# A change to a kernel

A Trainium2 kernel in Tile. Each change is traced through the code before it is run; then its result is given, and at the end why.

## The inputs

From the reference program:

~~~python
D_MODEL = 1024
BATCH = 1
SEQ = 1024
DEPTH = 1
D_S5 = 512
S5_GROUP = 16
S5_GROUPS = D_S5 // S5_GROUP
S5_STATE = 64
D_HY = 512
HY_ORDER = 2
HY_SHORT = 3
HY_BANDS = 16
HY_EMB = 1 + 2 * HY_BANDS
HY_HIDDEN = 64
HY_FAST_DECAY = math.log(1e-2) / 0.3
HY_SLOW_DECAY = math.log(1e-2) / 1.5
N_DIRS = 2
N_BRANCH = 2
D_FF = -(-8 * D_MODEL // (3 * 256)) * 256
D_IN = D_S5 + (HY_ORDER + 1) * D_HY + N_BRANCH * D_MODEL
EPS = 1e-6
kernel_name = "hybrid_s5_hyena_gated_encoder_block"
~~~

The reference program's inputs, by name, type and shape:

~~~text
x: float32 [1, 1024, 1024]
c: float32 [1, 1024]
ada_w: float32 [1, 1024, 6144]
ada_b: float32 [1, 6144]
norm1_g: float32 [1, 1024]
norm2_g: float32 [1, 1024]
w_in: float32 [1, 1024, 4096]
s5_lam_re: float32 [1, 2, 32, 64]
s5_lam_im: float32 [1, 2, 32, 64]
s5_log_step: float32 [1, 2, 32]
s5_b_re: float32 [1, 2, 32, 64, 16]
s5_b_im: float32 [1, 2, 32, 64, 16]
s5_c_re: float32 [1, 2, 32, 16, 64]
s5_c_im: float32 [1, 2, 32, 16, 64]
s5_d: float32 [1, 512]
s5_glu_w: float32 [1, 512, 512]
s5_glu_b: float32 [1, 512]
hy_conv_w: float32 [1, 3, 1536]
hy_conv_b: float32 [1, 1536]
hy_ffn_w1: float32 [1, 33, 64]
hy_ffn_b1: float32 [1, 64]
hy_ffn_w2: float32 [1, 64, 64]
hy_ffn_b2: float32 [1, 64]
hy_ffn_w3: float32 [1, 64, 2048]
hy_ffn_b3: float32 [1, 2048]
hy_freq: float32 [1, 64]
hy_decay: float32 [1, 2048]
hy_bias: float32 [1, 2, 512]
w_branch_a: float32 [1, 512, 1024]
w_branch_b: float32 [1, 512, 1024]
w_out: float32 [1, 1024, 1024]
ffn_w_gu: float32 [1, 1024, 5632]
ffn_w_down: float32 [1, 2816, 1024]
final_g: float32 [1024]
~~~

## The kernel

This version passes the check below. Parts that the changes do not touch are left out, as marked.

~~~python
from contextlib import ExitStack
import numpy as np
import concourse.bass as bass
import concourse.tile as tile
from concourse import mybir
F32 = mybir.dt.float32
F32R = mybir.dt.float32r
I32 = mybir.dt.int32
ACTF = mybir.ActivationFunctionType
ALU = mybir.AluOpType
PSUM = bass.MemoryType.PSUM
DRAM = bass.MemoryType.DRAM
L = 1024
P = 128
MAGIC = 12582912.0
TWO_PI = 6.283185307179586
# ... lines 17 to 19 left out
def _round12(a):
    a32 = np.asarray(a, np.float32)
    b = a32.view(np.uint32).astype(np.uint64)
    lsb = (b >> 12) & 1
    b = ((b + 0x7FF + lsb) >> 12) << 12
    return b.astype(np.uint32).view(np.float32)
def _split_const(a):
    hi = _round12(a)
    return hi, _round12(np.asarray(a, np.float64) - hi.astype(np.float64))
def _slot_times():
    j = np.arange(P)
# ... lines 31 to 35 left out
def make_constants():
# ... lines 37 to 42 left out
    t = np.arange(P)[:, None]
    q = np.arange(P)[None, :]
# ... lines 45 to 49 left out
    k = np.arange(256)
    delta = pi * (2 * n + 1) / 2048
    phi = pi * (2 * n[:, None] + 1) / 512
    rot = np.stack([np.cos(phi * k), np.sin(phi * np.where(k == 0, 256, k))]) * np.cos(delta)[:, None]
    tiles = lambda a: a.reshape(2, 2, P, 256).transpose(2, 0, 1, 3).reshape(P, -1)
    dft = np.concatenate([tiles(rot), dct4(256), d2, a1, s2, s4, d2.T, s2.T, tiles(rot.transpose(0, 2, 1))], axis=1)
    hi, lo = _split_const(dft[:, :A5T_OFF])
    m = [2 * k[:P], (2 * k[:P] - 1) % 512, 2 * k[P:], 2 * k[P:] - 1]
    k = [2 * i + 1 for i in m]
    s = [(-1.0) ** i for i in m]
    m = np.concatenate(ts[:2])
    k += [2 * (2 * m[i * P:(i + 1) * P] + 1) for i in range(2)]
    s += [(-1.0) ** m[i * P:(i + 1) * P] for i in range(2)]
    k += [4 * (2 * np.arange(P) + 1), 8 * np.arange(P)]
    s += [np.ones(P), np.ones(P)]
    ph = pi * np.array(k) / 2048
    s = np.array(s)
    c1 = np.cos(ph) / 1024
    s1 = s * np.sin(ph) / 1024
    c2 = c1.copy()
    c1[7, 0] = 1.0 / 2048
    c2[7, 0] = 0.0
    c1b, s1b = c1[7].copy(), s1[7].copy()
    c1b[0], s1b[0] = 0.0, 1.0 / 2048
    tab = np.zeros((P, 64))
    tab[:, 0:8] = c1.T
    tab[:, 8:16] = s1.T
    tab[:, 16:24] = -c2.T
    tab[:, 24], tab[:, 25] = c1b, s1b
    t01 = np.arange(L + 1, dtype=np.float32) / np.float32(1023)
    for i in range(8):
        tab[:, 26 + i] = -t01[ts[i]]
        tab[:, 34 + i] = -t01[ts[i] + 1]
    tab[:, T_ROUND:T_ROUND + 2] = -1.0
    tab[65, T_ROUND] = tab[1, T_ROUND + 1] = 0.0
    tab[:, T_TAN:T_TAN + 2] = np.tan(delta).reshape(2, P).T
    tab[:, T_NTAN:T_NTAN + 2] = -tab[:, T_TAN:T_TAN + 2]
    tab[1:, T_E] = 1.0
    slot = np.concatenate(ts)
    bands = np.linspace(1e-4, 15, 16, dtype=np.float32)
    feats = np.zeros((33, 2 * L), np.float32)
    for s_ in range(2):
        tt = (slot + s_).astype(np.float32)
        ang = (np.float32(2.0 * np.pi) * tt[:, None] * bands[None, :] / np.float32(L)).astype(np.float32)
        feats[0, s_ * L:(s_ + 1) * L] = tt / np.float32(1023)
        feats[1:17, s_ * L:(s_ + 1) * L] = np.cos(ang).T
        feats[17:33, s_ * L:(s_ + 1) * L] = np.sin(ang).T
    return {
        "c_ident": np.eye(P, dtype=np.float32),
        "c_dft": dft.astype(np.float32),
        "c_dft_hi": hi.astype(np.float32),
# ... lines 101 to 107 stand in the diff
def bc(ap):
    return ap.bitcast(F32)
def split(E, src, hi, lo, lo_eng=None):
    E.nc.scalar.copy(hi, src)
    (lo_eng or E.nc.vector).tensor_tensor(out=lo, in0=src, in1=bc(hi), op=ALU.subtract)
def mm3(E, out, lhs, rhs, start, stop, shared=False):
    n = len(lhs)
    for i in range(n):
        (lh, ll), (rh, rl) = lhs[i], rhs[i]
        first, last = start and i == 0, stop and i == n - 1
        E.nc.tensor.matmul(out=out, lhsT=lh, rhs=rh, start=first, stop=False, skip_group_check=shared)
        E.nc.tensor.matmul(out=out, lhsT=lh, rhs=rl, start=False, stop=False, skip_group_check=shared)
        E.nc.tensor.matmul(out=out, lhsT=ll, rhs=rh, start=False, stop=last, skip_group_check=shared)
def rooms(pool, suffix=""):
    at = pool if callable(pool) else lambda tag: pool
    return lambda tag, shape, name=None, dt=F32, bufs=1: \
        at(tag + suffix).tile(shape, dt, tag=tag + suffix, name=name or tag, bufs=bufs)
def col(ap, i):
    return ap[:, i:i + 1]
def sin_reduced(E, pool, out, a, n):
    nc = E.nc
    k = E.cv.tile([P, n], F32, tag="hk", name="sin_k", bufs=2)
    nc.vector.tensor_scalar(out=k, in0=a, scalar1=1.0 / TWO_PI, scalar2=MAGIC, op0=ALU.mult, op1=ALU.add)
    nc.vector.tensor_scalar(out=k, in0=k, scalar1=MAGIC, scalar2=None, op0=ALU.subtract)
    for c in (C_HI, C_MID, C_LO):
        nc.vector.scalar_tensor_tensor(out=a, in0=k, scalar=-c, in1=a, op0=ALU.mult, op1=ALU.add)
    nc.scalar.activation(out=out, in_=a, func=ACTF.Sin)
def emit_mlp(E, fp, ps):
    nc = E.nc
    feat, w1, w2 = E.mlp_in
    fb = fp.tile([P, 2], F32, name="fb")
    freq = col(E.pf, PF_FR)
    nc.vector.tensor_scalar(out=fb, in0=E.pf[:, PF_FB:PF_FB + 2], scalar1=freq, scalar2=None, op0=ALU.mult)
    for t in range(2):
        c = slice(512 * t, 512 * t + 512)
        h = None
        for layer in range(2):
            a = fp.tile([P, 512], F32, tag="sin_a", name="sin_a", bufs=2)
            pt = ps.tile([P, 512], F32, tag="hps", name="hps", bufs=2)
            if layer == 0:
                for s in range(2):
                    nc.tensor.matmul(out=pt[64 * s:64 * s + 64], lhsT=w1,
                                     rhs=feat[:, s * L + 512 * t:s * L + 512 * t + 512], start=True, stop=True)
            else:
# ... lines 152 to 155 left out
        for s in range(2):
            r, z = slice(64 * s, 64 * s + 64), slice(64 - 64 * s, 128 - 64 * s)
            for out in (E.hid, E.hid1):
                nc.scalar.copy(out[r, s, c], h[r])
            nc.vector.tensor_tensor(out=E.hid[z, s, c], in0=h[r], in1=bc(E.hid[r, s, c]), op=ALU.subtract)
            nc.scalar.copy(E.hid1[z, s, c], E.ones[z, 0:1].to_broadcast([64, 512]))
def emit_filters(E):
    nc, d = E.nc, E.d
    sp = lambda: ps.tile([P, 2, 256], F32, tag="sp", name="sp", bufs=3)
    with ExitStack() as ctx:
        fp = ctx.enter_context(E.tc.tile_pool(name="flt", bufs=1, reuse_waits="tile"))
        ps = ctx.enter_context(E.tc.tile_pool(name="flt_ps", bufs=2, space=PSUM, reuse_waits="tile"))
        for o in range(2):
            for hf in range(2):
# ... lines 170 to 175 left out
                for s in range(2):
# ... lines 177 to 180 left out
                    nc.sync.dma_start(out=w3[z.start:z.start + 2, s], in_=d["hy_ffn_b3"][:, c].to_broadcast([2, 256]))
# ... lines 182 to 184 left out
                nc.sync.dma_start(out=dec, in_=src.to_broadcast([P, 2, 256]))
# ... lines 186 to 189 left out
                nc.scalar.copy(w3h, wd)
                nc.scalar.copy(w3r, w3)
# ... lines 192 to 194 left out
                nc.scalar.activation(out=dec, in_=dec, func=ACTF.Abs)
                ET = fp.tile([P, 8, 256], F32, tag="E", name="ET")
                OT = fp.tile([P, 8, 256], F32, tag="O", name="OT")
                for i in range(8):
# ... lines 199 to 204 left out
                    for s in range(2):
                        nc.scalar.activation(out=ex[:, s], in_=dec[:, s], func=ACTF.Exp,
                                             scale=col(E.tab, 26 + 8 * s + i))
# ... lines 208 to 216 left out
                for ft in (7, 6, 4, 5, 0, 1, 2, 3):
                    if ft >= 4:
                        pt = spectrum(E, sp, ft, parts)
                    elif ft % 2 == 0:
                        both = fp.tile([P, 2, 2, 256], F32, tag="ze", name="both")
                        spectrum_odd(E, sp, ft // 2, parts, [both[:, 0], both[:, 1]])
# ... lines 223 to 227 left out
                    for j in range(nk):
                        nc.scalar.activation(out=kt[:, j], in_=pt[:, 0], func=ACTF.Copy,
                                             scale=col(E.tab, combos[j][0]))
# ... lines 231 to 234 left out
def fold(E, room, Tc, Ts):
    nc = E.nc
    V, GP = nc.vector, nc.gpsimd
    one = Ts is Tc
# ... lines 239 to 243 left out
    def put(s, i, src, eng):
        if one:
            parts[s].append((src,))
        else:
            split(E, src, *parts[s][i], eng)
    def butterflies(T):
        ze = room("ze", [P, 4, 256])
        V.tensor_tensor(out=ze, in0=T[:, 0:4], in1=T[:, 7:3:-1], op=ALU.add)
        zo = T[:, 0:4]
        V.tensor_tensor(out=zo, in0=zo, in1=T[:, 7:3:-1], op=ALU.subtract)
        return ze, zo
    def even_c(ze, w):
        q = room("fq", [P, 2, 256])
        V.tensor_tensor(out=q, in0=ze[:, 0:2], in1=ze[:, 3:1:-1], op=ALU.add)
        V.tensor_tensor(out=w[:, 0:2], in0=ze[:, 0:2], in1=ze[:, 3:1:-1], op=ALU.subtract)
        GP.tensor_tensor(out=w[:, 2], in0=q[:, 0], in1=q[:, 1], op=ALU.subtract)
        GP.tensor_tensor(out=w[:, 3], in0=q[:, 0], in1=q[:, 1], op=ALU.add)
        put("even", 0, w, GP)
    def even_s(zo, w):
        q = room("fq", [P, 2, 256])
        V.tensor_tensor(out=q, in0=zo[:, 0:2], in1=zo[:, 3:1:-1], op=ALU.subtract)
        V.tensor_tensor(out=w[:, 1::-1], in0=zo[:, 0:2], in1=zo[:, 3:1:-1], op=ALU.add)
        GP.tensor_tensor(out=w[:, 2], in0=q[:, 0], in1=q[:, 1], op=ALU.add)
        GP.tensor_tensor(out=w[:, 3], in0=q[:, 0], in1=q[:, 1], op=ALU.subtract)
        put("even", 1, w, GP)
    def odd(i, z, w):
        if one:
# ... lines 271 to 273 left out
            GP.tensor_tensor(out=w[:, 0:2], in0=w[:, 0:2], in1=z[:, 0:2], op=ALU.add)
            GP.tensor_tensor(out=w[:, 2:4], in0=w[:, 2:4], in1=z[:, 3:1:-1], op=ALU.add)
# ... lines 276 to 297 left out
def transform(E, out, offs, rhs, start, stop, shared=False):
# ... lines 299 to 304 left out
        E.nc.tensor.matmul(out=out, lhsT=c32(E, offs[i]), rhs=rhs[i][0], start=start and i == 0,
                           stop=stop and i == n - 1, skip_group_check=shared)
def spectrum(E, sp, ft, parts):
    out = sp()
# ... lines 309 to 316 left out
def butterfly(E, out, a, b, special, eng):
# ... lines 318 to 322 left out
    else:
        for o, op in zip(out, (ALU.add, ALU.subtract)):
            eng.tensor_tensor(out=o, in0=a, in1=b, op=op)
def spectrum_odd(E, sp, k, parts, out):
    for m in range(2):
        pt = sp()
# ... lines 329 to 331 left out
        if m == 0:
            E.nc.scalar.copy(out[1], pt)
        else:
            butterfly(E, out, out[1], pt, k == 0, E.nc.vector)
def combine_even(E, room, inv, product):
# ... lines 337 to 341 left out
        bank = inv("EA")
# ... lines 343 to 347 left out
    nc.scalar.copy(m4, banks[1])
    m3 = room("t2", [P, 2, 256], "m3", bufs=2)
    nc.scalar.copy(m3, banks[0])
    G = [room("g", [P, 2, 256], "G", bufs=4) for _ in range(2)]
    nc.gpsimd.tensor_tensor(out=G[0], in0=m3, in1=m4, op=ALU.add)
    TT(out=G[1], in0=m3, in1=m4, op=ALU.subtract)
# ... lines 354 to 356 left out
        for bank, i in ((EC, 0), (ES, 1)):
# ... lines 358 to 362 left out
    for n in range(2):
        TT(out=ce[:, n], in0=EC[:, n], in1=G[n][:, 0], op=ALU.add)
        TT(out=ce[:, 3 - n], in0=G[n][:, 0], in1=EC[:, n], op=ALU.subtract)
        TT(out=so[:, 2 * n], in0=ES[:, 1 - n], in1=G[n][:, 1], op=ALU.add)
        TT(out=so[:, 3 - 2 * n], in0=ES[:, 1 - n], in1=G[n][:, 1], op=ALU.subtract)
    return ce, so
def combine_odd(E, room, inv, g, ce, so, y):
    V = E.nc.vector
    for i, z in enumerate((so, ce[:, 3::-1])):
        U, W = inv("U"), inv("W")
        for m, bank in enumerate((U, W)):
# ... lines 374 to 376 left out
        for out, own, other, t in ((z[:, 0:2], U, W, T_NTAN), (z[:, 3:1:-1], W, U, T_TAN)):
# ... lines 378 to 383 left out
    V.tensor_tensor(out=y[:, 0:4], in0=ce, in1=so, op=ALU.add)
    E.nc.gpsimd.tensor_tensor(out=y[:, 7:3:-1], in0=ce, in1=so, op=ALU.subtract)
def times_filter(E, room, X, o, hf, ft):
# ... lines 387 to 390 left out
    nc.vector.tensor_tensor(out=t2, in0=X[:, ::-1], in1=kt[:, 1:2].to_broadcast([P, 2, 256]), op=ALU.mult)
# ... lines 392 to 396 left out
    else:
        nc.vector.tensor_tensor(out=X, in0=X, in1=kt[:, 0:1].to_broadcast([P, 2, 256]), op=ALU.mult)
# ... lines 399 to 402 left out
def long_conv(E, room, inv, sp, T, o, hf, out):
    parts = fold(E, room, T, T)
    yield
    def even(ft):
        X = room("t1", [P, 2, 256], "X", bufs=2)
        E.nc.scalar.copy(X, spectrum(E, sp, ft, parts))
# ... lines 409 to 411 left out
    for k in range(2):
        X = [room("t1", [P, 2, 256], "X", bufs=2) for _ in range(2)]
        spectrum_odd(E, sp, k, parts, X)
# ... lines 415 to 422 left out
def hyena_half(E, room, ps, hf):
    nc = E.nc
    slots = lambda name: room("T", [P, 8, 256], name)
    inv = lambda name: ps.tile([P, 2, 256], F32, tag=f"inv{hf}", name=name, bufs=2)
    sp = lambda name="sp": ps.tile([P, 2, 256], F32, tag=f"sp{hf}", name=name)
    T, x1 = slots("T"), room("x", [P, 8, 256], "x1")
    nc.sync.dma_start(out=T, in_=E.vT[hf])
    nc.sync.dma_start(out=x1, in_=E.x1T[hf])
    y = yield from long_conv(E, room, inv, sp, T, 0, hf, lambda: slots("y"))
# ... lines 432 to 437 left out
    y = yield from long_conv(E, room, inv, sp, y, 1, hf, lambda: slots("yy"))
    for th in range(2):
        for c in range(2):
            pt = (inv if c or th else sp)("yT").rearrange("p a (b q) -> p (a b) q", q=P)
# ... lines 442 to 449 left out
def side_by_side(*gens):
    out, left = {}, dict(enumerate(gens))
# ... lines 452 to 460 left out
def emit_hyena(E, fill):
    nc, d = E.nc, E.d
    with ExitStack() as ctx:
        hp = [ctx.enter_context(E.tc.tile_pool(name=f"hy{i}", bufs=1, reuse_waits="tile")) for i in range(3)]
        where = {t: i for i, tags in enumerate(HY_ROOMS) for t in tags}
        room = [rooms(lambda tag: hp[where.get(tag, 2)], str(hf)) for hf in range(2)]
        ps = ctx.enter_context(E.tc.tile_pool(name="hy_ps", bufs=1, space=PSUM, reuse_waits="tile"))
        E.c32 = E.dft.tile([P, A5T_OFF], F32, tag="hi", name="c32")
        E.c32t = E.dft.tile([P, NCONST - A5T_OFF], F32, tag="lo", name="c32t")
# ... lines 470 to 472 left out
        at = E.tc.cur_priority
# ... lines 474 to 487 left out
def cmul(E, pool, out, a, b, shape, tag, eng=None, conj=False):
    eng = eng or E.nc.vector
    for k, op in enumerate((ALU.add, ALU.subtract) if conj else (ALU.subtract, ALU.add)):
        t = [pool.tile(shape, F32, tag=f"{tag}{i}", name=f"{tag}{i}") for i in range(2)]
        pairs = ((a[0], b[0]), (a[1], b[1])) if k == 0 else ((a[1], b[0]), (a[0], b[1]))
        for i in range(2):
            eng.tensor_tensor(out=t[i], in0=pairs[i][0], in1=pairs[i][1], op=ALU.mult)
        eng.tensor_tensor(out=out[k], in0=t[0], in1=t[1], op=op)
def s5_params(E, op, sp, ps):
    nc, d = E.nc, E.d
    V = nc.vector
    G = 32
    n = [0]
    scr = sp.tile([P, 56, G], F32, name="s5scr")
# ... lines 502 to 506 left out
        V.tensor_scalar(out=out, in0=a, scalar1=s1, scalar2=s2, op0=op0, op1=op1 or ALU.bypass)
# ... lines 508 to 510 left out
        V.tensor_tensor(out=out, in0=a, in1=b, op=op)
# ... lines 512 to 514 left out
        V.scalar_tensor_tensor(out=out, in0=a, scalar=s, in1=b, op0=op0, op1=op1)
# ... lines 516 to 522 left out
    def exp_parts(x):
# ... lines 524 to 531 left out
        tt(q, r, ALU.add, out=q)
        ts(k, 127.0, 8388608.0, ALU.add, ALU.mult, out=k)
        ki = sp.tile([P, G], I32, tag="ki", name="ki")
# ... lines 535 to 538 left out
    def load_t(name):
        raw = sp.tile([G, P], F32, tag="raw", name="raw", bufs=2)
        for s in range(2):
            nc.sync.dma_start(out=raw[:, 64 * s:64 * s + 64], in_=d[name][0, s])
        pt = ps.tile([P, G], F32, tag="tt", name="ptr", bufs=2)
        nc.tensor.transpose(pt, raw, E.ident[0:G, 0:G])
        o = new()
        nc.scalar.copy(o, pt)
# ... lines 547 to 549 left out
    for s in range(2):
        nc.sync.dma_start(out=ls[64 * s:64 * s + 64], in_=d["s5_log_step"][0, s:s + 1].to_broadcast([64, G]))
    sc, e = exp_parts(ls)
    step = tt(sc, e)
    tt(step, sc, ALU.add, out=step)
# ... lines 555 to 558 left out
    tt(em1, sc, ALU.add, out=em1)
# ... lines 560 to 568 left out
    stt(s, 1.0, h, ALU.add, ALU.mult, out=s)
# ... lines 570 to 576 left out
    num = tt(em1, m2, ALU.subtract)
    den = tt(lre, lre)
    t = tt(lim, lim)
    tt(den, t, ALU.add, out=den)
    V.reciprocal(den, den)
    cre, cim = new(), new()
    tt(num, lre, out=cre)
    tt(aim, lim, out=t)
    tt(cre, t, ALU.add, out=cre)
    tt(cre, den, out=cre)
    tt(aim, lre, out=cim)
    tt(num, lim, out=t)
    tt(cim, t, ALU.subtract, out=cim)
    tt(cim, den, out=cim)
    r8 = tt(mag, mag)
    tt(r8, r8, out=r8)
    tt(r8, r8, out=r8)
    w = ts(th, 1.0 / TWO_PI, 1536.0, ALU.mult, ALU.add)
    ts(w, 1536.0, op0=ALU.subtract, out=w)
    for c in (C_HI, C_MID, C_LO):
        stt(w, -c, th, out=th)
    wl = ts(th, 1.0 / TWO_PI)
    u8 = (ts(tt(s, s), -2.0, 1.0, ALU.mult, ALU.add), stt(s, 2.0, cc, ALU.mult, ALU.mult))
    for _ in range(3):
        sq = (new(), new())
        cmul(E, sp, sq, u8, u8, [P, G], "u8t")
        u8 = sq
    pw = [sp.tile([P, 9, G], F32, name=f"pw{i}") for i in range(2)]
    V.memset(pw[0][:, 0], 1.0)
    V.memset(pw[1][:, 0], 0.0)
    for i, a in enumerate((are, aim)):
        V.tensor_copy(pw[i][:, 1], a)
    for m in (1, 2, 4):
        b = [pw[i][:, m:m + 1].to_broadcast([P, m, G]) for i in range(2)]
        cmul(E, sp, [pw[i][:, m + 1:2 * m + 1] for i in range(2)], [pw[i][:, 1:m + 1] for i in range(2)], b,
             [P, m, G], f"pwt{m}_")
    ec = [op.tile([P, 9, G], F32, name=f"ec{i}") for i in range(2)]
    eb = [op.tile([P, 8, G], F32, name=f"eb{i}") for i in range(2)]
    f, b = slice(0, 64), slice(64, 128)
    ebt = [sp.tile([P, 8, G], F32, name=f"ebt{i}") for i in range(2)]
    for i in range(2):
        nc.scalar.copy(ec[i][f], pw[i][f])
        nc.scalar.copy(ec[i][b, 0], pw[i][b, 0])
        nc.scalar.copy(ec[i][b, 1:9], pw[i][b, 8:0:-1])
# ... lines 621 to 630 stand in the diff
    f, b = slice(0, 64), slice(64, 128)
    with ExitStack() as ctx:
        op = ctx.enter_context(E.tc.tile_pool(name="s5k", bufs=1, reuse_waits="tile"))
        ps = ctx.enter_context(E.tc.tile_pool(name="s5_ps", bufs=1, space=PSUM, reuse_waits="tile"))
        cs = op.tile([P, 8], F32, name="cs2")
        nc.scalar.activation(out=cs, in_=E.pf[:, PF_C:PF_C + 8], func=ACTF.Silu)
        nc.vector.tensor_copy(E.cs, cs)
# ... lines 638 to 644 stand in the diff
        V.memset(halfpi, float(np.pi / 2))
        dcol = op.tile([64, 8], F32, name="dcol")
        nc.sync.dma_start(out=dcol, in_=d["s5_d"][0].rearrange("(q r) -> r q", r=64))
        diag = op.tile([64, 16], F32, name="diag")
        V.tensor_copy(diag, E.ident[0:64, 0:16])
        for g in range(1, 4):
            V.tensor_tensor(out=diag, in0=diag, in1=E.ident[0:64, 16 * g:16 * g + 16], op=ALU.add)
        bz = [op.tile([P, 640], F32, name=f"bz{k}") for k in range(2)]
        W = P + 2
        xs = [op.tile([P, 4, W], F32, name=f"xs{k}") for k in range(2)]
        rd = op.tile([P, 4, W], F32, name="rd")
        for t in bz + xs + [rd]:
            GP.memset(t, 0.0)
        T = lambda tag, shape=None, bufs=1: sp.tile(shape or [P, 4, P], F32, tag=tag, name=tag, bufs=bufs)
# ... lines 659 to 671 stand in the diff
            pt = ps.tile([P, 2, 64], F32, tag="tt", name="tc", bufs=2)
            for i in range(2):
                nc.tensor.transpose(pt[:, i], craw[i], E.ident[0:64, 0:64])
            ct = T("ct", [P, 2, 64])
            nct = T("nct", [P, 2, 64])
            nc.scalar.copy(ct, pt)
            nc.scalar.mul(nct, pt, -1.0)
            cv = lambda ap, i: ap[:, i].rearrange("p (g c) -> p g c", g=4)
            CC = [T(f"cc{i}", [P, 4, 9, 16], 2) for i in range(2)]
            sh = [P, 4, 9, 16]
            for k, (c_, sgn) in enumerate(((ct, ALU.subtract), (nct, ALU.add))):
                tmp = [T(f"rt{i}", sh) for i in range(2)]
# ... lines 684 to 691 stand in the diff
            for i in range(2):
                pt = ps.tile([P, 4, P], F32, tag="tt", name="tt", bufs=2)
                for g in range(4):
                    nc.tensor.transpose(pt[:, g], Bw[i][:, g].rearrange("p t c -> p (t c)"), E.ident)
                bt = T(f"BT{i}")
                nc.scalar.copy(bt, pt)
                BT.append(bt)
            for k in range(2):
                for s in range(2):
                    r = slice(64 * s, 64 * s + 64)
                    o = bz[k][r, 64 * s:64 * s + 576].rearrange("p (q x) -> p q x", x=144)[:, :, 0:16]
                    nc.scalar.copy(o, Bb[k][r])
            kp = ps.tile([P, 9, 16], F32, tag="tt", name="kp", bufs=2)
            for g in range(4):
                for k in range(2):
                    nc.tensor.matmul(out=kp, lhsT=bz[k][:, P * g:P * g + P], rhs=CC[k][:, g],
                                     start=(g == 0 and k == 0), stop=(g == 3 and k == 1))
            Kt = T("Kt", [P, 9, 16])
            kb = T("kb", [64, 16])
            nc.scalar.copy(Kt, kp)
            nc.scalar.copy(kb, kp[b, 0])
            V.scalar_tensor_tensor(out=kb, in0=diag, scalar=dcol[:, q:q + 1], in1=kb, op0=ALU.mult, op1=ALU.add)
            V.tensor_tensor(out=Kt[f, 0], in0=kp[f, 0], in1=kb, op=ALU.add)
            line = E.klines[gs].rearrange("g c x -> (g c) x")
            nc.sync.dma_start(out=line[:, 112:240], in_=Kt[f, 0:8].rearrange("p i c -> p (i c)"))
            nc.sync.dma_start(out=line[:, 0:112], in_=Kt[b, 2:9].rearrange("p i c -> p (i c)"))
            D = T("D", bufs=2)
            for t in range(8):
                nc.sync.dma_start(out=D[16 * t:16 * t + 16],
                                  in_=E.klines[gs, :, 16 * (7 - t):16 * (7 - t) + P].rearrange("g c x -> c g x"))
            U = T("U", bufs=2)
            nc.sync.dma_start(out=U, in_=E.uS[gs].rearrange("g t c j -> (t c) g j"))
            J = lambda ap: ap[:, gs].unsqueeze(2).to_broadcast([P, 4, P])
            ph, kk, co, si = T("ph"), T("phk"), T("cos"), T("sin")
            for g in range(4):
                nc.scalar.activation(out=ph[:, g], in_=j8[:, 0], func=ACTF.Copy, scale=col(wh, 4 * q + g))
            V.tensor_scalar(out=kk, in0=ph, scalar1=MAGIC, scalar2=None, op0=ALU.add)
            V.scalar_tensor_tensor(out=ph, in0=kk, scalar=MAGIC, in1=ph, op0=ALU.subtract, op1=ALU.subtract)
            for g in range(4):
                V.scalar_tensor_tensor(out=ph[:, g], in0=j8[:, 0], scalar=col(wl, 4 * q + g), in1=ph[:, g],
                                       op0=ALU.mult, op1=ALU.subtract)
            nc.scalar.activation(out=kk, in_=ph, func=ACTF.Abs)
# ... lines 734 to 747 stand in the diff
                V.tensor_tensor(out=p[0], in0=bu[i], in1=co, op=ALU.mult)
                V.tensor_tensor(out=p[1], in0=bu[1 - i], in1=si, op=ALU.mult)
                V.tensor_tensor(out=xs[i][:, :, 1:P + 1], in0=p[0], in1=p[1], op=sgn)
            S = [T(f"S{i}", [P, 4, W]) for i in range(2)]
            fl = lambda ap: ap.rearrange("p g j -> p (g j)")
# ... lines 753 to 768 stand in the diff
                    nc.tensor.matmul(out=yp[:, g], lhsT=CC[k][:, g, 1:9].rearrange("p i c -> p (i c)"), rhs=M[k][:, g],
                                     start=k == 0, stop=False)
                nc.tensor.matmul(out=yp[:, g], lhsT=D[:, g], rhs=U[:, g], start=False, stop=True)
            z = T("z")
            nc.scalar.copy(z, yp)
            nc.sync.dma_start(out=E.zS[q // 2][4 * (q % 2):4 * (q % 2) + 4].rearrange("g t c j -> (t c) g j"), in_=z)
def emit_consts(E, cp):
    nc, d = E.nc, E.d
    E.ident = cp.tile([P, P], F32, name="ident")
    nc.sync.dma_start(out=E.ident, in_=d["c_ident"])
    E.ones = cp.tile([P, P], F32, name="ones")
    nc.vector.memset(E.ones, 1.0)
def emit_dft(E, cp):
    nc, d = E.nc, E.d
    E.tab = cp.tile([P, 64], F32, name="tab")
    nc.sync.dma_start(out=E.tab, in_=d["c_tab"])
    E.dft_hi, E.dft_lo = (E.dft.tile([P, A5T_OFF], F32R, tag=n, name="dft_" + n) for n in ("hi", "lo"))
    nc.gpsimd.dma_start(out=E.dft_hi, in_=d["c_dft_hi"])
    nc.gpsimd.dma_start(out=E.dft_lo, in_=d["c_dft_lo"])
PK_ADA, PK_N1, PK_N2, PK_GB, PK_CW, PK_CB = 0, 48, 56, 64, 68, 104
PF_C, PF_FB, PF_FR = 0, 8, 10
def load_setup(E, fp):
    nc, d = E.nc, E.d
    first = fp.tile([11, P], F32, name="first")
    rows = E.wp.tile([P, P], F32, tag="wf", name="rows", bufs=2)
    nc.vector.memset(rows, 0.0)
    nc.sync.dma_start(out=first[PF_C:PF_C + 8], in_=d["c"].rearrange("a (r p) -> (a r) p", p=P))
    for off, name in ((PF_FB, "hy_ffn_b1"), (PF_FB + 1, "hy_ffn_b2"), (PF_FR, "hy_freq")):
        nc.sync.dma_start(out=first[off:off + 1].rearrange("a (s c) -> a s c", s=2),
                          in_=d[name].unsqueeze(1).to_broadcast([1, 2, 64]))
    for off, n, name in ((PK_ADA, 48, "ada_b"), (PK_N1, 8, "norm1_g"), (PK_N2, 8, "norm2_g"), (PK_GB, 4, "s5_glu_b"),
                         (PK_CB, 12, "hy_conv_b")):
        nc.gpsimd.dma_start(out=rows[off:off + n], in_=d[name].rearrange("a (r p) -> (a r) p", p=P))
    nc.gpsimd.dma_start(out=rows[PK_CW:PK_CW + 36], in_=d["hy_conv_w"][0].rearrange("k (r p) -> (k r) p", p=P))
    feat = fp.tile([33, 2 * L], F32, name="feat")
    w1 = fp.tile([33, 64], F32, name="w1")
    w2 = fp.tile([P, P], F32, name="w2")
    nc.sync.dma_start(out=w1, in_=d["hy_ffn_w1"][0])
    nc.sync.dma_start(out=feat, in_=d["c_feat"])
    nc.vector.memset(w2, 0.0)
    for s in range(2):
        r = slice(64 * s, 64 * s + 64)
        nc.sync.dma_start(out=w2[r, r], in_=d["hy_ffn_w2"][0])
    E.rows, E.mlp_in = (first, rows), (feat, w1, w2)
def emit_setup(E, cp):
    nc = E.nc
    E.pf, E.pk = (cp.tile([P, n], F32, name=f"pk{n}") for n in (11, P))
    for rows, out in zip(E.rows, (E.pf, E.pk)):
        n = rows.shape[0]
        pt = E.mm.tile([P, n], F32, tag="mm", name="pkp")
        nc.tensor.transpose(pt, rows, E.ident[0:n, 0:n])
        nc.vector.tensor_copy(out, pt)
    E.cs = cp.tile([P, 8], F32, name="cs")
    nc.scalar.activation(out=E.cs, in_=E.pf[:, PF_C:PF_C + 8], func=ACTF.Silu)
    E.mod = cp.tile([P, 4, 8], F32, name="mod")
# ... lines 824 to 849 left out
def emit_ada_end(E, psum, chunks, room):
    nc = E.nc
    for n, q in enumerate(chunks):
# ... lines 853 to 862 left out
def mod_columns(E, q, acc, psum, out, gain=None):
    nc = E.nc
    pt = psum.tile([P, 8], F32, tag="mm", name="modp")
# ... lines 866 to 870 left out
def sum_sq(E, x, junk, out):
    E.nc.scalar.activation(out=junk, in_=x, func=ACTF.Square, accum_out=out)
def inv_rms(E, ss, n=1):
    nc = E.nc
    V = nc.vector
    v, r, w = (ss[:, i * n:i * n + n] for i in range(3))
    V.tensor_scalar(out=v, in0=v, scalar1=1.0 / L, scalar2=1e-6, op0=ALU.mult, op1=ALU.add)
    nc.scalar.activation(out=r, in_=v, func=ACTF.Sqrt)
    V.reciprocal(r, r)
    V.scalar_tensor_tensor(out=w, in0=r, scalar=-0.5, in1=r, op0=ALU.mult, op1=ALU.mult)
    V.tensor_tensor(out=w, in0=w, in1=v, op=ALU.mult)
    V.scalar_tensor_tensor(out=r, in0=w, scalar=1.5, in1=r, op0=ALU.add, op1=ALU.mult)
    return r
def normalised_T(E, psum, tag, xs, dg, k):
    pt = psum.tile([P, 4, P], F32, tag=tag, name="xT")
    for i in range(4):
        E.nc.tensor.matmul(out=pt[:, i], lhsT=xs[i][:, P * k:P * k + P], rhs=dg[:, i], start=True, stop=True)
# ... lines 888 to 891 left out
        E.nc.vector.tensor_scalar(out=dg[:, i], in0=E.ident, scalar1=col(r, i), scalar2=None, op0=ALU.mult)
    return dg
def load_w(E, ap, kt=8, cols=P, tile=None):
# ... lines 895 to 897 left out
    h, l = (tile(i, [P, kt, cols]) if tile else E.wp.tile([P, kt, cols], F32R, tag=t, name=t, bufs=2)
            for i, t in enumerate(("wh", "wl")))
# ... lines 900 to 904 left out
def load_ada1(E, ap, n):
# ... lines 906 to 908 left out
        E.nc.sync.dma_start(out=w, in_=src)
# ... lines 910 to 915 left out
    for i, t in enumerate(w):
        E.nc.sync.dma_start(out=t, in_=src[:, m * i:m * i + m])
    return lambda k: w[k // m][:, k % m]
def emit_mod1(E, ap, ps, blocks):
    nc = E.nc
    V = nc.vector
    acc = ap.tile([P, L], F32, name="shacc")
    row = ap.tile([1, L], F32, name="scrow")
    for n, c in enumerate(ADA1):
# ... lines 925 to 937 left out
        else:
# ... lines 939 to 941 left out
            nc.scalar.copy(row[:, r], pt)
    pt = ps.tile([P, 16], F32, tag="mcol", name="mcol")
# ... lines 944 to 947 left out
    V.tensor_tensor(out=E.mod[:, 0:2].rearrange("p a b -> p (a b)"), in0=pt, in1=E.pk[:, PK_ADA:PK_ADA + 16], op=ALU.add)
    V.scalar_tensor_tensor(out=E.mod[:, 1], in0=E.mod[:, 1], scalar=1.0, in1=E.pk[:, PK_N1:PK_N1 + 8],
                           op0=ALU.add, op1=ALU.mult)
# ... lines 951 to 958 left out
        E.nc.sync.dma_start(out=x, in_=E.d["x"][0, P * t:P * t + P])
# ... lines 960 to 965 left out
def emit_norm1(E):
    nc = E.nc
    for th in range(2):
        xs = E.x8[4 * th:4 * th + 4]
        dg = diagonals(E, E.wp, "wl", E.r1[th])
        for k in range(8):
            pt = normalised_T(E, E.mm, "mm", xs, dg, k)
            h = E.cv.tile([P, 512], F32, tag="hk", name="hk", bufs=2)
            scale, shift = col(E.mod[:, 1], k), col(E.mod[:, 0], k)
            if k % 2:
                nc.scalar.activation(out=h, in_=pt, func=ACTF.Identity, scale=scale, bias=shift)
            else:
                nc.vector.tensor_scalar(out=h, in0=pt, scalar1=scale, scalar2=shift, op0=ALU.mult, op1=ALU.add)
# ... lines 979 to 986 left out
def proj(E, c, halves=(0, 1)):
    w = load_w(E, E.d["w_in"][0, :, P * c:P * c + P])
    for th in halves:
        pt = E.mm.tile([P, 512], F32, tag="mm", name="pj")
# ... lines 991 to 993 left out
def emit_conv(E, ct):
    nc = E.nc
    V = nc.vector
# ... lines 997 to 999 left out
    for r, pt in proj(E, 4 + ct):
        nc.scalar.copy(u[:, r], pt)
        nc.scalar.activation(out=a[:, r], in_=pt, func=ACTF.Identity, scale=w[1], bias=col(E.pk, PK_CB + ct))
    pt = u
    M, A = ALU.mult, ALU.add
    V.scalar_tensor_tensor(out=a[:, 1:L], in0=pt[:, 0:L - 1], scalar=w[0], in1=a[:, 1:L], op0=M, op1=A)
    if ct >= 8:
        V.scalar_tensor_tensor(out=a[:, 0:L - 1], in0=pt[:, 1:L], scalar=w[2], in1=a[:, 0:L - 1], op0=M, op1=A)
# ... lines 1008 to 1011 left out
    V.scalar_tensor_tensor(out=s[:, :, 0], in0=u4[:, :, 1:P + 1], scalar=w[2], in1=a4[:, :, 0:P], op0=M, op1=A)
    V.scalar_tensor_tensor(out=s[:, :, 1, P - 1:0:-1], in0=u4[:, :, P + 1:256], scalar=w[2], in1=a4[:, :, P:255],
                           op0=M, op1=A)
    V.scalar_tensor_tensor(out=s[:, 0:3, 1, 0], in0=u4[:, 1:4, 0], scalar=w[2], in1=a4[:, 0:3, 255], op0=M, op1=A)
    V.tensor_copy(s[:, 3, 1, 0:1], a[:, L - 1:L])
    E.turn.append((ct, s))
def emit_turn(E):
    nc = E.nc
    for ct, s in E.turn:
        dst = (E.vT if ct < 4 else E.x1T)[(ct % 4) // 2]
        o = P * (ct % 2)
        for g in (0, 4):
# ... lines 1024 to 1027 left out
            nc.scalar.copy(tt, tp)
            nc.sync.dma_start(out=dst[:, g:g + 4, o:o + P], in_=tt)
    E.turn = []
def emit_u(E, ct):
    u = E.cv.tile([P, 8, P], F32, tag="cv", name="us", bufs=3)
    for r, pt in proj(E, ct):
        E.nc.scalar.copy(u[:, :, r.start // 8:r.stop // 8], pt.rearrange("p (j t) -> p t j", t=8))
    for g in range(8):
        E.nc.sync.dma_start(out=E.uS[8 * ct + g].rearrange("t c j -> c t j"), in_=u[16 * g:16 * g + 16])
GATES_A = 12
def emit_gates_a(E):
    for c in range(16):
# ... lines 1040 to 1042 left out
        for r, pt in proj(E, 16 + c, halves):
            E.nc.scalar.activation(out=g[:, r], in_=pt, func=ACTF.Tanh, scale=0.5)
        E.nc.sync.dma_start(out=E.gates[c, :, r0], in_=g[:, r0])
def emit_gates_b(E, psum):
    nc = E.nc
    for c in range(GATES_A, 16):
        w = load_w(E, E.d["w_in"][0, :, 2048 + P * c:2048 + P * c + P])
        pt = psum.tile([P, 512], F32, tag="mm", name="gp")
        dense(E, pt, w, lambda k: E.hT[k, 0], 8)
        g = E.gp.tile([P, 512], F32, tag="g", name="g", bufs=4)
        nc.scalar.activation(out=g, in_=pt, func=ACTF.Tanh, scale=0.5)
        nc.sync.dma_start(out=E.gates[c, :, 0:512], in_=g)
def emit_glu(E):
    nc, d = E.nc, E.d
    V = nc.vector
    hb = E.cp.tile([P, 4], F32, name="hb")
    V.tensor_scalar(out=hb, in0=E.pk[:, PK_GB:PK_GB + 4], scalar1=0.5, scalar2=None, op0=ALU.mult)
    nat = lambda ap: ap.rearrange("p (j t) -> p t j", t=8)
    with E.tc.tile_pool(name="glu", bufs=1, reuse_waits="tile") as zp:
        zf = []
        zh, zl = ([zp.tile([P, L], F32R, name=f"z{n}{i}") for i in range(4)] for n in "hl")
        for i in range(4):
# ... lines 1065 to 1067 left out
            nc.scalar.activation(out=f, in_=f, func=ACTF.Gelu_apprx_tanh)
            nc.scalar.copy(nat(zh[i]), f)
            V.tensor_tensor(out=nat(zl[i]), in0=f, in1=nat(bc(zh[i])), op=ALU.subtract)
            zf.append(f)
        for c in range(4):
            w = load_w(E, d["s5_glu_w"][0, :, P * c:P * c + P], 4)
            sg = E.cv.tile([P, L], F32, tag="cv", name="sg", bufs=3)
            for th in range(2):
# ... lines 1076 to 1078 left out
                nc.scalar.activation(out=sg[:, r], in_=pt, func=ACTF.Tanh, bias=col(hb, c), scale=0.5)
# ... lines 1080 to 1087 left out
    return E.h0.tile([P, 512], F32R, tag=t, name="z" + t)
# ... lines 1089 to 1114 left out
    V = nc.vector
# ... lines 1116 to 1118 left out
    with E.tc.tile_pool(name="brb", bufs=1, reuse_waits="tile") as zp:
# ... lines 1120 to 1135 left out
def norm2_rows(E, pool, ps, tag, sq):
    nc = E.nc
    ss = E.cp.tile([P, 12], F32, name="ss2")
    nc.vector.tensor_reduce(out=ss[:, 0:4], in_=sq, op=ALU.add, axis=mybir.AxisListType.X)
# ... lines 1140 to 1143 left out
    pt = ps.tile([P, 512], F32, tag=tag, name="rrow")
    nc.tensor.matmul(out=pt, lhsT=E.ones, rhs=dg.rearrange("p a b -> p (a b)"), start=True, stop=True)
    row = pool("rrow", [P, 512])
    nc.scalar.copy(row, pt)
    return row
def norm2(E, out, xs, k, row, ps, tag):
    nc = E.nc
    pt = ps.tile([P, 4, P], F32, tag=tag, name="xT2")
    for i in range(4):
        nc.tensor.transpose(pt[:, i], xs[i][:, P * k:P * k + P], E.ident)
    pt = pt.rearrange("p a b -> p (a b)")
    scale, shift = (col(E.mod[:, i], k) for i in (3, 2))
    if k % 2:
        nc.scalar.activation(out=out, in_=pt, func=ACTF.Identity, scale=scale)
        nc.gpsimd.tensor_tensor(out=out, in0=out, in1=row, op=ALU.mult)
    else:
        nc.vector.scalar_tensor_tensor(out=out, in0=pt, scalar=scale, in1=row, op0=ALU.mult, op1=ALU.mult)
    nc.scalar.activation(out=out, in_=out, func=ACTF.Identity, bias=shift)
def emit_out(E, psum, x1, even, between):
    nc, d = E.nc, E.d
    V = nc.vector
    with E.tc.tile_pool(name="wo", bufs=1, reuse_waits="tile") as op, \
            E.tc.tile_pool(name="n2", bufs=3, space=PSUM, reuse_waits="tile") as ps:
        for th in range(2):
            xs = x1[4 * th:4 * th + 4]
            sq = E.cp.tile([P, 4, 4], F32, name="sq")
            for q in range(4):
                cs = slice(256 * q, 256 * q + 256)
                wh, wl = ((op if q % 2 else even).tile([P, 8, 256], F32R, tag=t, name=t) for t in ("woh", "wol"))
                for k in range(0, 8, 4):
# ... lines 1174 to 1176 left out
                    split(E, f, wh[:, k:k + 4], wl[:, k:k + 4])
                for i in range(4):
                    pt = psum.tile([P, 256], F32, tag="mm", name="wop")
                    r = slice(P * i, P * i + P)
                    mm3(E, pt, [(E.mT[k, th][0][:, r], E.mT[k, th][1][:, r]) for k in range(8)],
                        [(wh[:, k], wl[:, k]) for k in range(8)], True, True)
# ... lines 1183 to 1210 left out
def emit_norm2_end(E, fp, ps, x1, sq, close, more, step):
    nc = E.nc
    V = nc.vector
# ... lines 1214 to 1216 left out
    V.tensor_reduce(out=ss[:, 0:4], in_=sq, op=ALU.add, axis=mybir.AxisListType.X)
# ... lines 1218 to 1220 left out
        V.tensor_scalar(out=dg[:, i], in0=E.ident, scalar1=col(r, i), scalar2=None, op0=ALU.mult)
# ... lines 1222 to 1228 left out
    for k in range(8):
        pt = normalised_T(E, ps, "b", x1[4:8], dg, k)
        h = room("h2", [P, 512])
        nc.scalar.activation(out=h, in_=pt, func=ACTF.Identity, scale=col(E.mod[:, 3], k), bias=col(E.mod[:, 2], k))
# ... lines 1233 to 1240 left out
    at = [(lambda: pool.tile([P, 512], F32R, tag="a", name="h2T")) if i < 2 else mine for i in range(4)]
# ... lines 1242 to 1257 left out
def emit_gu(E, fp, ps, begin):
    nc, d = E.nc, E.d
    V = nc.vector
    u = lambda name: fp.tile([P, 512], F32, tag="u", name=name, bufs=NU)
    bank = lambda: ps.tile([P, 512], F32, tag="b", name="gu")
    def weights(f, A):
# ... lines 1264 to 1267 left out
        gh, gl = (E.wp.tile([P, 8, P], F32R, tag=t, name=t, bufs=2) for t in ("wh", "wl"))
# ... lines 1269 to 1282 left out
        V.tensor_tensor(out=s1, in0=u1, in1=u2, op=ALU.add)
# ... lines 1284 to 1298 left out
    def gate(A):
# ... lines 1300 to 1304 left out
        nc.scalar.copy(p1, X)
# ... lines 1306 to 1308 left out
        nc.scalar.activation(out=s, in_=X, func=ACTF.Silu)
# ... lines 1310 to 1312 left out
        nc.scalar.copy(p5, Z)
# ... lines 1314 to 1318 left out
        V.tensor_tensor(out=g2, in0=Y, in1=p1, op=ALU.add)
        V.tensor_tensor(out=g2, in0=Z, in1=g2, op=ALU.add)
        nc.scalar.activation(out=g2, in_=g2, func=ACTF.Silu)
# ... lines 1322 to 1324 left out
        V.tensor_tensor(out=a2, in0=Y, in1=p1, op=ALU.add)
        V.tensor_tensor(out=a2, in0=a2, in1=p5, op=ALU.add)
        V.tensor_tensor(out=a2, in0=a2, in1=g2, op=ALU.mult)
# ... lines 1328 to 1330 left out
        V.tensor_tensor(out=a1, in0=Y, in1=p1, op=ALU.add)
        V.tensor_tensor(out=a1, in0=a1, in1=s, op=ALU.mult)
        E.act += [a1, a2]
        yield
    def each(gs, n=1):
        for _ in range(n):
            for g in gs:
                next(g)
    for j in range(FH):
        E.act = []
        A = [{}, {}]
        prep = [weights(f, a) for f, a in zip((j, j + FH), A)]
        two = [gate(a) for a in A]
# ... lines 1344 to 1357 left out
        S = [u("S") for _ in range(4)]
        strassen_a(V.tensor_tensor, a11, a12, a21, a22, *S)
        for n, t in zip(("A11", "A12", "A22", "S1", "S2", "S3", "S4"), [a11, a12, a22] + S):
            nc.sync.dma_start(out=E.ad[n][j], in_=t)
def load_a(E, t, n, j):
    E.nc.sync.dma_start(out=t, in_=E.ad[n][j])
def load_b(E, t, i, h, j):
    r = (FH * (i - 1) + j) * P
    E.nc.sync.dma_start(out=t, in_=E.d["ffn_w_down"][0, r:r + P, 512 * (h - 1):512 * h])
def down_step(E, out, a, b, start, stop, tiles=range(4)):
# ... lines 1368 to 1373 left out
def emit_down_begin(E, fp, ps):
    X = banks(ps)
    for j in range(EARLY):
        ops = []
        for n in range(2):
# ... lines 1379 to 1383 left out
            t = E.wp.tile([P, 2, 512], F32R, tag=("wh", "wl")[n], name="dop", bufs=2) if j < 2 else \
# ... lines 1385 to 1389 left out
def emit_down(E, fp, ps, X):
    nc, d = E.nc, E.d
    V, GP = nc.vector, nc.gpsimd
# ... lines 1393 to 1397 left out
    def operand(src, eng):
        t = fp.tile([P, 2, 512], F32R, tag="op", name="dop", bufs=25)
        split(E, src, t[:, 0], t[:, 1], eng)
# ... lines 1401 to 1410 left out
    def b(n, j):
# ... lines 1412 to 1427 left out
        return operand(t, GP if j % 3 == 2 else V)
    def product(out, na, nb, start, j0=0, groups=(range(4),)):
        ops = []
        for tiles in groups:
# ... lines 1432 to 1440 left out
    def add(t, h, c, own=None):
# ... lines 1442 to 1444 left out
    def done(t, h):
        sum_sq(E, y[t, h], v("junk"), sq[:, t, h:h + 1])
        GP.tensor_tensor(out=y[t, h], in0=y[t, h], in1=half(fg, h), op=ALU.mult)
# ... lines 1448 to 1455 left out
    for t in product(X, "A11", "B11", True, EARLY):
        p1.append(v("p1"))
        nc.scalar.copy(p1[t], X[t])
    Y = banks(ps)
    g2, fg = (fp.tile([P, L], F32, name=n) for n in ("g2r", "fg"))
    nc.sync.dma_start(out=g2, in_=E.g2d.to_broadcast([P, L]))
    nc.sync.dma_start(out=fg, in_=d["final_g"].rearrange("(a c) -> a c", a=1).to_broadcast([P, L]))
# ... lines 1463 to 1475 left out
    for t in product(X, "S1", "T1", True):
        p5.append(v("p5"))
        nc.scalar.copy(p5[t], X[t])
# ... lines 1479 to 1493 left out
    E = Env()
    E.tc, E.nc, E.d = tc, tc.nc, d
# ... lines 1496 to 1500 left out
        E.kspec = D("kspec", [2, 2, 8, P, 3, 256])
        E.vT, E.x1T = D("vT", [2, P, 8, 256]), D("x1T", [2, P, 8, 256])
        E.x2, E.za = D("x2", [4, P, L]), D("za", [4, P, 2, L])
        E.klines, E.uS = D("klines", [32, 16, 240]), D("uS", [32, 8, 16, P])
# ... lines 1505 to 1594 left out
_OUTS = [((1, 1024, 1024), "float32")]
def kernel(**inputs):
# ... lines 1597 to 1603 left out
    for name, a in [(n, inputs[n]) for n in _INS] + list(make_constants().items()):
        a = _np.ascontiguousarray(a)
        arrays[f"in_{name}_dram"] = a
        args[name] = nc.dram_tensor(f"in_{name}_dram", a.shape, _mybir.dt.from_np(a.dtype), kind="ExternalInput").ap()
    for i, (shape, dtype) in enumerate(_OUTS):
        dt = _mybir.dt.from_np(_np.dtype(dtype))
# ... lines 1610 to 1615 left out
~~~

## The check

Each version is built for the chip and then run in the instruction-level simulator with its race detector on. The run must end, and the outputs must be finite and agree with the reference within bounds. A version can fail by a data race, a semaphore race, a deadlock, NaN or inf, wrong values, a read of memory that it has not written, or a refusal by the build. The simulator fills memory that was never written with NaN and refuses most reads of bytes that still belong to an earlier tile. Tile gives a tile its slot at its first write; tiles of one tag take their slots in the order in which the code first writes them, while other ready work may be reordered; a deadlock over slots is found when the kernel is built. The race detector takes semaphore waits and drains, with what follows from them, as order. Queue order serves between TensorE's matmuls and transposes, except in the row-tile case below; on another engine it does not order a compute instruction's write after an earlier compute instruction's read, whatever the distance. It also counts as data races, when nothing orders them, two engines on one PSUM bank and 32-partition quadrant, reads included; two matmuls from different row tiles of one tiling mode into one bank and quadrant; and two Pool instructions in which different Q7 cores both read or both write the same 16 partitions, the cores being counted from each operand's start partition. A wait on an engine's compute instruction covers its earlier compute instructions. Most reads of SBUF or PSUM bytes last written under another tensor's name are refused, padding included.

## Change 1, to the kernel above

~~~diff
--- before.py
+++ after.py
@@ -101,7 +101,7 @@
         "c_dft_lo": lo.astype(np.float32),
         "c_tab": tab.astype(np.float32),
         "c_feat": feats,
-        "c_j8": np.repeat(np.stack([8.0 * np.arange(P), 8.0 * np.arange(P)[::-1]]).astype(np.float32), 64, axis=0),
+        "c_j8": np.repeat(8.0 * np.arange(P, dtype=np.float32)[None], P, axis=0),
     }
 class Env:
     pass
@@ -621,10 +621,16 @@
         nc.scalar.copy(ebt[i][f], pw[i][f, 7::-1])
         nc.scalar.copy(ebt[i][b], pw[i][b, 0:8])
     cmul(E, sp, eb, ebt, [x.unsqueeze(1).to_broadcast([P, 8, G]) for x in u8], [P, 8, G], "ebm", conj=True)
-    keep = op.tile([P, 5, G], F32, name="s5keep")
-    for i, a in enumerate((cre, cim, r8, w, wl)):
+    Bb = [op.tile([P, G, 16], F32, name=f"bb{i}") for i in range(2)]
+    raw = [sp.tile([P, G, 16], F32, name=f"braw{i}") for i in range(2)]
+    for x, n in zip(raw, ("re", "im")):
+        for s in range(2):
+            nc.sync.dma_start(out=x[64 * s:64 * s + 64], in_=d["s5_b_" + n][0, s].rearrange("g p c -> p g c"))
+    cmul(E, sp, Bb, raw, [x.unsqueeze(2).to_broadcast([P, G, 16]) for x in (cre, cim)], [P, G, 16], "bt")
+    keep = op.tile([P, 3, G], F32, name="s5keep")
+    for i, a in enumerate((r8, w, wl)):
         nc.gpsimd.tensor_copy(keep[:, i], a)
-    return (keep[:, 0], keep[:, 1]), keep[:, 2], keep[:, 3], keep[:, 4], ec, eb
+    return Bb, keep[:, 0], keep[:, 1], keep[:, 2], ec, eb
 def emit_s5(E, before):
     nc, d = E.nc, E.d
     V, GP = nc.vector, nc.gpsimd
@@ -638,7 +644,7 @@
         j8 = op.tile([P, 1, P], F32, name="j8")
         nc.sync.dma_start(out=j8[:, 0], in_=d["c_j8"])
         with E.tc.tile_pool(name="s5p", bufs=1, reuse_waits="tile") as pp:
-            coef, r8, wh, wl, ec, eb = s5_params(E, op, pp, ps)
+            bball, r8, wh, wl, ec, eb = s5_params(E, op, pp, ps)
             before()
         sp = ctx.enter_context(E.tc.tile_pool(name="s5", bufs=1, reuse_waits="tile"))
         halfpi = op.tile([P, 1], F32, name="halfpi")
@@ -659,13 +665,10 @@
         beside = E.dft.tile([P, 4, 4, P], F32, tag="ax", name="beside")
         for q in range(8):
             gs = slice(4 * q, 4 * q + 4)
-            B4 = lambda ap, n: ap[:, gs].unsqueeze(2).to_broadcast([P, 4, n])
-            braw = [T(f"braw{i}", [P, 4, 16], 2) for i in range(2)]
-            craw = [T(f"craw{i}", [64, P], 2) for i in range(2)]
+            craw = [T(f"craw{i}", [64, P]) for i in range(2)]
             for s in range(2):
                 r = slice(64 * s, 64 * s + 64)
                 for i, n in enumerate(("re", "im")):
-                    nc.sync.dma_start(out=braw[i][r], in_=d["s5_b_" + n][0, s, gs].rearrange("g p c -> p g c"))
                     nc.sync.dma_start(out=craw[i][:, r], in_=d["s5_c_" + n][0, s, gs].rearrange("g c p -> (g c) p"))
             e4 = lambda ap, n, m: ap[:, :, gs].rearrange("p t g -> p g t").unsqueeze(3).to_broadcast([P, 4, n, m])
             b4 = lambda ap, n, m: ap.unsqueeze(2).to_broadcast([P, 4, n, m])
@@ -684,8 +687,7 @@
                 for i in range(2):
                     V.tensor_tensor(out=tmp[i], in0=b4(cv(c_, i), 9, 16), in1=e4(ec[i ^ k], 9, 16), op=ALU.mult)
                 V.tensor_tensor(out=CC[k], in0=tmp[0], in1=tmp[1], op=sgn)
-            Bb = [T(f"bb{i}", [P, 4, 16], 2) for i in range(2)]
-            cmul(E, sp, Bb, braw, [B4(coef[0], 16), B4(coef[1], 16)], [P, 4, 16], "bt", GP)
+            Bb = [x[:, gs] for x in bball]
             Bw = [T(f"bw{i}", [P, 4, 8, 16]) for i in range(2)]
             cmul(E, sp, Bw, [b4(x, 8, 16) for x in Bb], [e4(x, 8, 16) for x in eb], [P, 4, 8, 16], "wt", GP)
             BT = []
@@ -734,14 +736,15 @@
             nc.scalar.activation(out=ph, in_=ph, func=ACTF.Sin, scale=float(np.pi))
             nc.scalar.activation(out=kk, in_=kk, func=ACTF.Sin, scale=-float(np.pi), bias=halfpi)
             nc.scalar.activation(out=co, in_=ph, func=ACTF.Square)
-            V.tensor_scalar(out=co, in0=co, scalar1=-2.0, scalar2=1.0, op0=ALU.mult, op1=ALU.add)
+            nc.scalar.activation(out=co, in_=co, func=ACTF.Identity, scale=-2.0, bias=1.0)
             V.scalar_tensor_tensor(out=si, in0=ph, scalar=2.0, in1=kk, op0=ALU.mult, op1=ALU.mult)
             nc.scalar.copy(rd[:, :, 1:P + 1], J(r8))
             bu = []
             for i in range(2):
                 pt = ps.tile([P, 4, P], F32, tag=f"bu{i}", name=f"bu{i}")
                 for g in range(4):
-                    nc.tensor.matmul(out=pt[:, g], lhsT=BT[i][:, g], rhs=U[:, g], start=True, stop=True)
+                    for r, x in ((f, U[:, g]), (b, U[:, g, ::-1])):
+                        nc.tensor.matmul(out=pt[r, g], lhsT=BT[i][:, g, r], rhs=x, start=True, stop=True)
                 bu.append(pt)
             for i, sgn in ((0, ALU.add), (1, ALU.subtract)):
                 p = [T(f"rt{k}") for k in range(2)]
@@ -753,16 +756,17 @@
             n = 4 * W
             for i in range(2):
                 o, r, x = fl(S[i]), fl(rd), fl(xs[i])
-                V.tensor_tensor_scan(out=o[f, 1:n], data0=r[f, 0:n - 1], data1=x[f, 0:n - 1], initial=0.0,
-                                     op0=ALU.mult, op1=ALU.add)
-                V.tensor_tensor_scan(out=o[b, n - 2::-1], data0=r[b, n - 1:0:-1], data1=x[b, n - 1:0:-1], initial=0.0,
+                V.tensor_tensor_scan(out=o[:, 1:n], data0=r[:, 0:n - 1], data1=x[:, 0:n - 1], initial=0.0,
                                      op0=ALU.mult, op1=ALU.add)
             M = [T(f"M{i}") for i in range(2)]
             for i, sgn, eng in ((0, ALU.subtract, V), (1, ALU.add, GP)):
                 p = [beside[:, 2 * (q % 2) + k] if i else T(f"rt{k}") for k in range(2)]
                 eng.tensor_tensor(out=p[0], in0=S[0][:, :, 1:P + 1], in1=(co, si)[i], op=ALU.mult)
                 eng.tensor_tensor(out=p[1], in0=S[1][:, :, 1:P + 1], in1=(si, co)[i], op=ALU.mult)
-                eng.tensor_tensor(out=M[i], in0=p[0], in1=p[1], op=sgn)
+                m = p[0] if i else T("z")
+                eng.tensor_tensor(out=m, in0=p[0], in1=p[1], op=sgn)
+                nc.scalar.copy(M[i][f], m[f])
+                nc.scalar.copy(M[i][b], m[b, :, ::-1])
             yp = ps.tile([P, 4, P], F32, tag="yp", name="yp")
             for g in range(4):
                 for k in range(2):
~~~

### Trace

1. Hunks in order.
- H1: `c_j8` becomes `8*j` on all 128 rows; rows 64..127 were reversed.
- H2: `s5_params` gains `Bb` (`bb0/1`, pool `op`, [128,32,16]), `raw` (`braw0/1`, pool `sp` = `s5p`), four DMAs and a VectorE `cmul` with tags `bt0/1`. `keep` shrinks to 3 rows.
- H3: the caller unpacks `bball`.
- H4: the per-q `braw` loads go; `craw` drops from 2 slots to 1.
- H5: the per-q `Bb` is the view `x[:, gs]`; one GpSimd `cmul` goes.
- H6: the `co` affine moves to ScalarE. The `bu` matmuls split into halves f and b, with `rhs=U[:, g, ::-1]` for b.
- H7: two scans become one over 128 partitions. `m` is `p[0]` or a `T("z")`, then copied into `M[i]`, the b half reversed.

2. H2, writers and readers. Each `raw[i]` gets partitions 0..63 (s=0) and 64..127 (s=1), all 32×16 elements, before `cmul` reads it. `cmul` k=0 writes `t0=a0*b0`, `t1=a1*b1`, `Bb[0]=t0-t1`; k=1 takes new `bt0/bt1` tiles, one slot each, after the k=0 readers. `cre`, `cim` are finished at `tt(cim, den, out=cim)`. All inputs start at partition 0. The return order r8, w, wl matches `r8, wh, wl`. `bball` lives in `op`, which outlasts the q loop, so q=0 reads g 0..3, q=4 reads 16..19, q=7 reads 28..31, all written.

3. Space per partition. `op`: +2×2048 B, −256 B (`keep` 640→384) = +3840 B. `s5p`: +4096 (`braw`) +4096 (`bt`) = +8192 B, so the setup phase grows by 12032 B. Pool `s5`: −1024 (`braw`), −1024 (`craw`), −1024 (`bb`), −512 (`bt`) = −3584 B, so the loop phase nets +256 B; tag `z` is reused at 2048 B. The other resident pools and `before()` are left out, so no total can be formed and this question stays open.

4. H4. Can one slot deadlock? `craw[i]` of trip q+1 waits for the transposes `nc.tensor.transpose(pt[:, i], craw[i], ...)` of trip q. Those depend on their own loads and a `tt` slot, not on trip q+1. No cycle. The `wt` `cmul` now waits on the VectorE write of `bball`, a tracked read after write.

5. H5. `nc.scalar.copy(o, Bb[k][r])` reads [64,4,16] with steps 16 and 1; `b4(x, 8, 16)` broadcasts the same view. Shapes are unchanged.

6. H6, ScalarE. `co = -2*co + 1` follows `Square` on the same engine, in place; Tile tracks both accesses of `co` and orders them. The Trainium skill, "ScalarE: Activation LUTs", states that scale and bias may be immediates and that identity sits in every table set. The value is cos(2πph), as before.

7. H6, matmuls. For each g: `lhsT=BT[i][:, g, r]` is [128,64], `rhs` [128,128], `out=pt[r, g]` [64,128]. Both use all 128 rows, so they are column tiles at 0 and 64, not row tiles; queue order serves. `pt` is 512 fp32, one bank. Does a `start=True` spoil a neighbour? It clears bits only, and each matmul also has `stop=True`, so nothing accumulates. g=0 writes columns 0..127, g=3 writes 384..511, on both halves: the bank is fully written before VectorE reads it, and VectorE is its only reader.

8. Is the reversed moving operand legal? `U[:, g, ::-1]` starts at element 128g+127 and steps −1 to 128g: g=0 covers 127..0, g=3 covers 511..384, inside the tile and inside what the DMA wrote. The Trainium skill does not say whether the moving operand may step backwards; its negative column step concerns weights only. The partition step in dim 0 is intact. A refusal remains possible and cannot be shown from the printed lines.

9. H7, scan, old b half. n = 4×130 = 520. Old: `o[518-k] = r[519-k]*state + x[519-k]`, so o[m] = x[m+1] + r[m+1]·o[m+1]. In a group, position j+1 of S holds the sum over chunks j' > j. Pads at positions 0 and 129 hold r=0 and x=0 from the memset, which resets the state. The phase at chunk j was 8·(127−j).

10. New b half. `bu[b, g, j'] = old bu[b, g, 127-j']`, with phase 8j' = 8·(127−j) for j = 127−j'. So `xs` new at j'+1 equals `xs` old at chunk 127−j'. The scan gives o[m] = x[m−1] + r[m−1]·o[m−1]; position j'+1 holds the sum over j'' < j', that is chunks above j. At j'=0 (j=127): o[1] = x[0] = 0; old o[128] = x[129] + 0 = 0. At j'=1 (j=126): o[2] = x[1] = chunk 127; old o[127] = x[128] = chunk 127. At j'=127 (j=0): 127 terms in both. Group edge: o[130] = x[129] = 0, o[131] = x[130] = 0. `rd` is constant along j. The two forms agree.

11. Unwritten bytes. The scan writes o[1..519]; o[0] is unwritten, and the readers take `S[:, :, 1:P + 1]`, flat 1..128 up to 391..518. None touches 0.

12. Un-reversal. `m[b, g, j']` uses `co`, `si` at j', the same phase as the old chunk 127−j'. `M[i][b] = m[b, :, ::-1]` restores chunk order; a negative step on a ScalarE input already appears in `pw[i][b, 8:0:-1]`, and here it stays in elements 127..0 of each group. `M[i][f]` and `M[i][b]` cover all 128 partitions. Other uses of `j8`: only the two `ph` lines, which serve both halves consistently.

13. Tag `z`, one slot. Trip q order: `m` (VectorE write), two ScalarE reads into `M[0]`, the `yp` matmuls, `z = T("z")` written by `nc.scalar.copy(z, yp)`, the DMA out. `z` needs `m` released, which needs the two copies, which `yp` needs anyway. `m` of trip q+1 waits for the DMA of `z` in trip q, which depends on trip q alone. The sequence m0, z0, m1, …, m7, z7 follows code order, with no cycle; each tile is fully written before being read.

14. `beside`. For i=1, `m = p[0]` is `beside[:, 0]` on even q and `[:, 2]` on odd q. GpSimd updates it in place, all operands from partition 0, so each core keeps its own 16 partitions. ScalarE reads it next; trip q+2 overwrites it. Is that write ordered after the ScalarE reads? It is the same tile `beside`, whose access history gives Tile a cross-engine write-after-read wait.

15. Weighing. The values match the old form term by term, no unwritten read or slot cycle turned up, and no unordered pair was found. Two build risks stay open: the reversed `rhs` and 12032 B more in the setup phase; neither is established. The riskiest new access is `rhs=U[:, g, ::-1]`, whose bytes are closed by `nc.sync.dma_start(out=U, ...)` filling the tile, and whose reversal is undone by `nc.scalar.copy(M[i][b], m[b, :, ::-1])`. The version is expected to pass, with a refusal by the build as the likeliest alternative.

Verdict before the run: it passes the check (chance of passing: 66 in 100).

### Result

The version passed the check. It also gave the right result on a Trainium2 chip.

## Why change 1 passed

A near version failed with a data race:

~~~text
PsumBankConflict: PSUM bank conflict (core 0): PE WRITE(yp_2987) and the earlier PE WRITE(yp_2987) both use PSUM bank 7, partitions 0-31, and nothing orders them: the earlier instruction is PE instruction #1373 and engine PE is only synchronized with PE instructions through #1340. PSUM collision: two Tensor Engine matmuls from different row tiles (stationary operands at SBUF partitions 0 and 64, tiling mode 64x128) write the same PSUM bank quadrant (partitions 0-127 and 0-127) without ordering. The PE array runs different row tiles of one tiling mode concurrently; on trn2 this is NRT error 1004 (PSUM_COLLISION) at 4 or more fp32 columns per matmul and silently wrong sums at 1-2 columns.
[cut]
~~~

From that version to this one:

~~~diff
--- before.py
+++ after.py
@@ -764,11 +764,13 @@
                 eng.tensor_tensor(out=p[0], in0=S[0][:, :, 1:P + 1], in1=(co, si)[i], op=ALU.mult)
                 eng.tensor_tensor(out=p[1], in0=S[1][:, :, 1:P + 1], in1=(si, co)[i], op=ALU.mult)
-                eng.tensor_tensor(out=M[i], in0=p[0], in1=p[1], op=sgn)
+                m = p[0] if i else T("z")
+                eng.tensor_tensor(out=m, in0=p[0], in1=p[1], op=sgn)
+                nc.scalar.copy(M[i][f], m[f])
+                nc.scalar.copy(M[i][b], m[b, :, ::-1])
             yp = ps.tile([P, 4, P], F32, tag="yp", name="yp")
             for g in range(4):
                 for k in range(2):
-                    w = CC[k][:, g, 1:9].rearrange("p i c -> p (i c)")
-                    nc.tensor.matmul(out=yp[:, g], lhsT=w[f], rhs=M[k][f, g], start=k == 0, stop=False)
-                    nc.tensor.matmul(out=yp[:, g], lhsT=w[b], rhs=M[k][b, g, ::-1], start=False, stop=False)
+                    nc.tensor.matmul(out=yp[:, g], lhsT=CC[k][:, g, 1:9].rearrange("p i c -> p (i c)"), rhs=M[k][:, g],
+                                     start=k == 0, stop=False)
                 nc.tensor.matmul(out=yp[:, g], lhsT=D[:, g], rhs=U[:, g], start=False, stop=True)
             z = T("z")
~~~

The backward half now runs in reversed chunk order, and that order must be undone before `yp`. The near version undid it inside the matmul, with `lhsT=w[f], rhs=M[k][f, g]` followed by `lhsT=w[b], rhs=M[k][b, g, ::-1]`. These are 64-row operands at partitions 0 and 64, each writing `yp[:, g]`: 128 partitions by 128 columns of one bank.

The message reports that shape: two writes of `yp_2987`, bank 7, tiling mode 64x128, PE #1373 unordered because PE was synchronized only through #1340. The pair is likely an adjacent `w[f]`, `w[b]`; the message does not name g or k.

The rule comes from the message and from the Trainium skill, "PSUM — Partial Sum Buffer", which agree that different row tiles of one tiling mode may not write one bank and quadrant unordered; the skill page adds that different column tiles may share a bank on disjoint partitions. At 128 columns both predict error 1004 on a chip (not run).

This version reverses on ScalarE, `nc.scalar.copy(M[i][b], m[b, :, ::-1])`, so `rhs=M[k][:, g]` spans all 128 rows and queue order serves. Its own split, `out=pt[r, g], lhsT=BT[i][:, g, r]`, cuts the stationary's columns: 128 rows each, outputs on partitions 0..63 and 64..127.

The trace in hindsight. Step 7 decided it: the split `bu` matmuls are column tiles, not row tiles. Steps 9, 10 and 12 matched the values. The trace never noted that the copies into `M[i]` keep the `yp` matmuls at 128 rows.

One reason in step 7 is false: "also has `stop=True`, so nothing accumulates". On a chip the last flag has no observable effect; each matmul overwrites because it has `start=True`.

The build settles step 3's doubt over 12032 B, which rested on left-out pools. The build and the chip run settle step 8's doubt over `rhs=U[:, g, ::-1]`. Step 12 rested the legality of the negative ScalarE step on `pw[i][b, 8:0:-1]` in the passing code; the chip run bears it out.

To carry over. When a change splits a matmul into halves that write one PSUM bank, check which axis is cut. Slicing the operands' partitions gives row tiles that collide unless ordered, while slicing the stationary's columns onto disjoint output quadrants gives column tiles that may share the bank.
